# Hybrid transformer layer: two FFNs, windowed attention and gated state-space mixing

A Trainium2 kernel in Tile, and a series of changes to it. Each change is traced through the code, then its result is given.

The kernel runs a gated feed-forward block with layer norm, a mixing block that combines sliding-window attention with a chunked state-space scan, an output projection with layer norm, and a second feed-forward block, for 512 tokens in four chunks of 128. Most matrix products split each fp32 operand into a high and a low `F32R` part and issue three matmuls; weights stream from HBM through the `raw`, `wh` and `wl` tags of `wp`. PSUM is shared through two tags of four one-bank tiles each, `acc` for long accumulations and `sm` for transposes, scores, short products and the first half of `down`. ScalarE and VectorE evacuate PSUM, GpSimd does masks, powers and some elementwise work, and `weave` interleaves the attention and scan generators between the large matmuls. Semaphores come from dependencies tracked on tiles, and a tile's slot is released once all its accessors are done.

## The inputs

The reference program's inputs, by name, type and shape:

~~~text
x: float32 [1, 512, 1024]
ffn1_w_gate: float32 [1, 1024, 2816]
ffn1_w_up: float32 [1, 1024, 2816]
ffn1_w_down: float32 [1, 2816, 1024]
ln1_g: float32 [1, 1024]
ln1_b: float32 [1, 1024]
w_in: float32 [1, 1024, 8736]
conv_w: float32 [1, 4, 3072]
conv_b: float32 [1, 3072]
dt_bias: float32 [1, 32]
a_log: float32 [1, 32]
d_skip: float32 [1, 32]
ssm_norm_w: float32 [1, 2048]
sinks: float32 [1, 16]
w_attn_branch: float32 [1, 1024, 1024]
w_ssm_branch: float32 [1, 2048, 1024]
w_out: float32 [1, 1024, 1024]
ln2_g: float32 [1, 1024]
ln2_b: float32 [1, 1024]
ffn2_w_gate: float32 [1, 1024, 2816]
ffn2_w_up: float32 [1, 1024, 2816]
ffn2_w_down: float32 [1, 2816, 1024]
ln3_g: float32 [1, 1024]
ln3_b: float32 [1, 1024]
~~~

## The kernel

This version passes the check below.

~~~python
import math
from contextlib import ExitStack
import concourse.bass as bass
import concourse.tile as tile
from concourse import mybir
from concourse._compat import with_exitstack
from concourse.masks import make_identity
F32 = mybir.dt.float32
F32R = mybir.dt.float32r
AF = mybir.ActivationFunctionType
ALU = mybir.AluOpType
P = 128
NT = 4
SEQ = 512
DM = 1024
DFF = 2816
NFF = DFF // P
NKV = 4
HD = 64
NG = 4
HPG = 8
NH = 32
OFF_K = 1024
OFF_V = 1280
OFF_Z = 1536
OFF_XBC = 3584
OFF_DT = 6656
OFF_GA = 6688
OFF_GS = 7712
ALPHA = 2.0 ** 0.25
LN_EPS = 1e-5
RMS_EPS = 1e-5
MASKED = -3.0e38
@with_exitstack
def hybrid_layer(
    ctx: ExitStack,
    tc: tile.TileContext,
    x, f1g, f1u, f1d, ln1g, ln1b, w_in, conv_w, conv_b, dt_bias, a_log, d_skip, norm_w, sinks,
    w_attn, w_ssm, w_out, ln2g, ln2b, f2g, f2u, f2d, ln3g, ln3b, out,
):
    nc = tc.nc
    x, out = x[0], out[0]
    f1g, f1u, f1d, f2g, f2u, f2d = (w[0] for w in (f1g, f1u, f1d, f2g, f2u, f2d))
    w_in, w_attn, w_ssm, w_out = (w[0] for w in (w_in, w_attn, w_ssm, w_out))
    keep = ctx.enter_context(tc.tile_pool(name="keep", bufs=1))
    wp = ctx.enter_context(tc.tile_pool(name="wp", bufs=4))
    psum = ctx.enter_context(tc.tile_pool(name="psum", bufs=4, space=bass.MemoryType.PSUM))
    dram = ctx.enter_context(tc.tile_pool(name="dram", bufs=1, space=bass.MemoryType.DRAM))
    def acc(name="acc"):
        return psum.tile([P, 512], F32, tag="acc", name=name)
    def sm(name="sm"):
        return psum.tile([P, 512], F32, tag="sm", name=name)
    def f(ap):
        return ap.bitcast(F32)
    heads = keep.tile([P, 3, NH], F32, name="heads")
    dtB, aB, dB = (heads[:, i] for i in range(3))
    ident = keep.tile([P, P], F32, name="ident")
    make_identity(nc, ident)
    ones = keep.tile([P, P], F32, name="ones")
    nc.vector.memset(ones, 1.0)
    upper = keep.tile([P, P], F32, name="upper")
    nc.gpsimd.affine_select(upper, ones, [[1, P]], ALU.is_ge, 0.0, base=0, channel_multiplier=-1)
    lower = keep.tile([P, P], F32, name="lower")
    nc.gpsimd.affine_select(lower, ones, [[-1, P]], ALU.is_gt, 0.0, base=0, channel_multiplier=1)
    lower_r = keep.tile([P, P], F32R, name="lower_r")
    nc.vector.tensor_copy(lower_r, lower)
    quarter = keep.tile([P, P], F32, name="quarter")
    nc.vector.tensor_scalar_mul(quarter, upper, 0.25)
    band = keep.tile([P, 2, P], F32, name="band")
    nc.vector.memset(band, 0.0)
    nc.gpsimd.affine_select(band[:, 0], band[:, 0], [[1, P]], ALU.is_gt, MASKED, base=0, channel_multiplier=-1)
    nc.gpsimd.affine_select(band[:, 1], band[:, 1], [[-1, P]], ALU.is_ge, MASKED, base=0, channel_multiplier=1)
    cols = keep.tile([P, 128], F32, name="cols")
    mhalf = cols[:, 120:124]
    nc.vector.memset(mhalf, -0.5)
    xT = keep.tile([P, 8, 2, SEQ], F32R, name="xT")
    x1d = dram.tile([SEQ, DM], F32, name="x1d")
    x2d = dram.tile([SEQ, DM], F32, name="x2d")
    m1d = dram.tile([8, P, SEQ], F32, name="m1d")
    gad = dram.tile([8, P, SEQ], F32, name="gad")
    gsd = dram.tile([8, P, SEQ], F32, name="gsd")
    def split_w(raw, n, shape, pool=None, own=0):
        h = (pool or wp).tile([P, 1024], F32R, tag="wh", name="wh", bufs=own or 4)
        l = (pool or wp).tile([P, 1024], F32R, tag="wl", name="wl", bufs=own or 4)
        nc.scalar.copy(h[:, :n], raw[:, :n])
        nc.vector.tensor_tensor(l[:, :n], raw[:, :n], f(h[:, :n]), ALU.subtract)
        a = shape[0]
        return (h[:, :n].rearrange("p (a b) -> p a b", a=a), l[:, :n].rearrange("p (a b) -> p a b", a=a))
    def fetch_w(*srcs):
        raw = wp.tile([P, 1024], F32, tag="raw", name="raw", bufs=3)
        a = srcs[0].shape[1]
        b = sum(s.shape[2] for s in srcs)
        rv = raw[:, :a * b].rearrange("p (a b) -> p a b", a=a)
        at = 0
        for s in srcs:
            nc.sync.dma_start(rv[:, :, at:at + s.shape[2]], s)
            at += s.shape[2]
        return raw, a * b, (a, b)
    def load_w(*srcs, pool=None, own=0):
        return split_w(*fetch_w(*srcs), pool=pool, own=own)
    def wcols(w, r0, nk, c0, n):
        return w[r0:r0 + nk * P, c0:c0 + n].rearrange("(k p) c -> p k c", p=P)
    cur = {}
    def mm3(ps, lh, ll, rh, rl, start, stop):
        nc.tensor.matmul(ps, lh, rh, start=start, stop=False)
        nc.tensor.matmul(ps, lh, rl, start=False, stop=False)
        cur["mm"] = nc.tensor.matmul(ps, ll, rh, start=False, stop=stop)
    def gemm_T(w, act, kk, col=0, ps=None, tok=slice(0, SEQ)):
        ps = ps or acc()
        wh, wl = w
        n = len(kk)
        for i, k in enumerate(kk):
            mm3(ps[:, tok], wh[:, i, col:col + P], wl[:, i, col:col + P], act[:, k, 0, tok], act[:, k, 1, tok], i == 0, i == n - 1)
        return ps
    def row_bcast(pool, vec, n, name):
        t = pool.tile([P, n], F32, name=name)
        nc.gpsimd.dma_start(t, vec.partition_broadcast(P))
        return t
    def split_act(dst, ps):
        a = nc.scalar.copy(dst[0], ps)
        b = nc.vector.tensor_tensor(dst[1], ps, f(dst[0]), ALU.subtract)
        return a.ins, b.ins
    def to_xT(t, b, r):
        ps = sm()
        for j in range(4):
            nc.tensor.transpose(ps[:, j * P:(j + 1) * P], r[:, j * P:(j + 1) * P], ident)
        d = xT[:, 4 * b:4 * b + 4]
        split_act((d[:, :, 0, t * P:(t + 1) * P], d[:, :, 1, t * P:(t + 1) * P]), ps.rearrange("p (j t) -> p j t", j=4))
    def norm_scale(sts, t, st, eps):
        mv = sts[:, 64 + 16 * t:80 + 16 * t]
        nc.vector.bn_aggr(mv[:, 0:2], st)
        nc.vector.tensor_scalar_add(mv[:, 2:3], mv[:, 1:2], eps)
        nc.gpsimd.tensor_tensor(mv[:, 3:4], mv[:, 2:3], mhalf[:, 0:1], ALU.pow)
        return mv[:, 0:1], mv[:, 3:4]
    def down(act, w, n_k, tail, own, scale, res, pool, gB, bB, eps, then):
        pss = [[None] * NT, [None] * NT]
        n2 = n_k // 2
        def mms(half, kk, w2, t):
            for j in range(2):
                k = 2 * kk + j
                tok = slice(t * P, (t + 1) * P)
                ps = pss[half][t]
                mm3(ps, act[:, k, 0, tok], act[:, k, 1, tok], w2[0][:, j], w2[1][:, j], k == 0, k == n_k - 1)
        tw = pool
        rs = []
        sts = pool.tile([P, P], F32, name="sts")
        for t in range(NT):
            r = pool.tile([P, DM], F32, name="r", bufs=4)
            nc.gpsimd.dma_start(r, res[t * P:(t + 1) * P, :])
            rs.append((r, sts[:, 16 * t:16 * t + 12].rearrange("p (a b) -> p a b", a=2)))
        def residual(half, t):
            r, st = rs[t]
            hs = slice(half * 512, half * 512 + 512)
            nc.vector.scalar_tensor_tensor(r[:, hs], pss[half][t], scale, r[:, hs], ALU.mult, ALU.add)
            nc.vector.bn_stats(st[:, half], r[:, hs])
        for half in range(2):
            pss[half] = [(sm if half == 0 else acc)(f"dn{half}{t}") for t in range(NT)]
            n_tail = tail if half == 1 else 0
            for kk in range(n2 - n_tail):
                w2 = load_w(wcols(w, kk * 256, 2, half * 512, 512))
                for t in range(NT):
                    mms(half, kk, w2, t)
            if half == 0:
                for t in range(NT):
                    residual(0, t)
        ws = [load_w(wcols(w, kk * 256, 2, 512, 512), pool=tw if i < own else None, own=own if i < own else 0)
              for i, kk in enumerate(range(n2 - tail, n2))]
        for t in range(NT):
            for i, w2 in enumerate(ws):
                mms(1, n2 - tail + i, w2, t)
            residual(1, t)
            r, st = rs[t]
            mu, rstd = norm_scale(sts, t, st, eps)
            for half in range(2):
                hs = slice(half * 512, half * 512 + 512)
                nc.vector.scalar_tensor_tensor(r[:, hs], r[:, hs], mu, gB[:, hs], ALU.subtract, ALU.mult)
                nc.vector.scalar_tensor_tensor(r[:, hs], r[:, hs], rstd, bB[:, hs], ALU.mult, ALU.add)
                then(t, half, r[:, hs])
    def ffn(wg, wu, wd, g, b, res, then, early=0, first=(), aside=None):
        with tc.tile_pool(name="ffn", bufs=1) as pool:
            gB = row_bcast(pool, g[0], DM, "gB")
            bB = row_bcast(pool, b[0], DM, "bB")
            hT = pool.tile([P, NFF, 2, SEQ], F32R, name="hT")
            pairs = {}
            def gate_up(i, toks):
                if i not in pairs:
                    ws = first if first and i == 0 else [load_w(wcols(w, 0, 8, i * P, P)) for w in (wg, wu)]
                    pairs[i] = [(w2, acc()) for w2 in ws]
                for w2, ps in pairs[i]:
                    gemm_T(w2, xT, range(8), ps=ps, tok=toks)
            for i in range(NFF):
                if early and i == 0:
                    for j in range(1):
                        gate_up(j, slice(0, early * P))
                gate_up(i, slice(early * P, SEQ) if early and i < 1 else slice(0, SEQ))
                pg, pu = (ps for _, ps in pairs.pop(i))
                t = pool.tile([P, SEQ], F32, tag="t", name="t", bufs=3)
                ins = nc.scalar.activation(t, pg, AF.Tanh, scale=0.5).ins
                if aside and i == 4:
                    aside(pool, ins)
                nc.vector.scalar_tensor_tensor(t, t, 1.0, pg, ALU.add, ALU.mult)
                nc.vector.tensor_tensor(t, t, pu, ALU.mult)
                split_act((hT[:, i, 0], hT[:, i, 1]), t)
            down(hT, wd, NFF, 4, 1, 0.25 / ALPHA, res, pool, gB, bB, LN_EPS / ALPHA ** 2, then)
    nc.scalar.activation(mhalf[:, 1:2], mhalf[:, 0:1], AF.Tanh)
    with tc.tile_pool(name="start", bufs=1) as pool:
        raw = fetch_w(wcols(f1g, 0, 8, 0, P))
        rs = []
        for k in range(8):
            rs.append(pool.tile([P, NT, P], F32, name="r0", bufs=8))
            nc.sync.dma_start(rs[k], x[:, k * P:(k + 1) * P].rearrange("(t p) c -> p t c", p=P))
        raw2 = fetch_w(wcols(f1u, 0, 8, 0, P))
        first = [split_w(*raw)]
        for k in range(8):
            ps = sm()
            for t in range(NT):
                nc.tensor.transpose(ps[:, t * P:(t + 1) * P], rs[k][:, t], ident)
            a, b = split_act((xT[:, k, 0], xT[:, k, 1]), ps)
        with tc.issue_after(a), tc.issue_after(b):
            first.append(split_w(*raw2))
    def small_operands(pool, ins):
        rows = pool.tile([P, 2, P], F32, tag="t", name="rows", bufs=3)
        nc.gpsimd.dma_start(rows[:96, 0], conv_w[0].rearrange("w (t p) -> (w t) p", p=P))
        nc.gpsimd.dma_start(rows[:24, 1], conv_b[0].rearrange("(t p) -> t p", p=P))
        for t, v in ((dtB, dt_bias), (aB, a_log), (dB, d_skip)):
            nc.gpsimd.dma_start(t, v[0].partition_broadcast(P))
        ps = sm()
        nc.tensor.transpose(ps[:, :96], rows[:96, 0], ident[:96, :96])
        nc.tensor.transpose(ps[:, 96:120], rows[:24, 1], ident[:24, :24])
        with tc.issue_after(ins):
            nc.scalar.copy(cols[:, :120], ps[:, :120])
            nc.scalar.activation(aB, aB, AF.Exp)
            nc.scalar.mul(aB, aB, -2.0)
            nc.scalar.mul(dB, dB, 0.5)
    def after(d):
        def then(t, half, r):
            nc.sync.dma_start(d[t * P:(t + 1) * P, half * 512:half * 512 + 512], r)
            to_xT(t, half, r)
        return then
    ffn(f1g, f1u, f1d, ln1g, ln1b, x, after(x1d), first=first, aside=small_operands)
    with tc.tile_pool(name="mix", bufs=1) as mix:
        dtv = mix.tile([P, NT, NH], F32, name="dtv")
        cst = {}
        def conv_tile(tl, pool):
            w = load_w(wcols(w_in, 0, 8, OFF_XBC + tl * P, P))
            ps = gemm_T(w, xT, range(8))
            if tl < 16:
                ct = mix.tile([P, SEQ], F32, name="ct", bufs=3)
            else:
                ct = pool.tile([P, SEQ], F32, name="BT" if tl < 20 else "CT")
            nc.scalar.activation(ct, ps, AF.Identity, bias=cols[:, 96 + tl:97 + tl], scale=cols[:, 72 + tl:73 + tl])
            for d in (1, 2, 3):
                i = (3 - d) * 24 + tl
                nc.vector.scalar_tensor_tensor(ct[:, d:], ps[:, :SEQ - d], cols[:, i:i + 1], ct[:, d:], ALU.mult, ALU.add)
            th = mix.tile([P, SEQ], F32, name="th", bufs=2)
            nc.scalar.activation(th, ct, AF.Tanh, scale=0.5)
            nc.vector.scalar_tensor_tensor(ct, th, 1.0, ct, ALU.add, ALU.mult)
            if tl < 16:
                g, i = tl // 4, tl % 4
                if i == 0:
                    cst["x", g] = pool.tile([P, NT, 512], F32, name="xn")
                dst = cst["x", g][:, :, i * P:(i + 1) * P]
            elif tl < 20:
                cst["B", tl - 16] = ct
                cst["Bn", tl - 16] = pool.tile([P, NT, P], F32, name="Bn")
                dst = cst["Bn", tl - 16]
            else:
                cst["C", tl - 20] = ct
                return
            def turn():
                ps = sm()
                for c in range(NT):
                    nc.tensor.transpose(ps[:, c * P:(c + 1) * P], ct[:, c * P:(c + 1) * P], ident)
                nc.scalar.copy(dst, ps.rearrange("p (c n) -> p c n", c=NT))
            return turn
        def z_tiles(g, pool):
            pss = []
            def part(k2):
                if k2 == 0:
                    pss.extend(acc("z") for _ in range(NT))
                w2 = load_w(wcols(w_in, k2 * 256, 2, OFF_Z + g * 512, 512))
                for t in range(NT):
                    tok = slice(t * P, (t + 1) * P)
                    for j in range(2):
                        k = 2 * k2 + j
                        mm3(pss[t], xT[:, k, 0, tok], xT[:, k, 1, tok], w2[0][:, j], w2[1][:, j], k == 0, k == 7)
                if k2 < 3:
                    return
                for t in range(NT):
                    zs = pool.tile([P, 512], F32, name="zs", bufs=4)
                    nc.scalar.activation(zs, pss[t], AF.Tanh, scale=0.5)
                    nc.vector.scalar_tensor_tensor(zs, zs, 1.0, pss[t], ALU.add, ALU.mult)
                    cst["z", g, t] = zs
            return [lambda k2=k2: part(k2) for k2 in range(4)]
        def xbc(g, pool):
            order = [4 * g + i for i in range(4)] + [16 + g, 20 + g]
            return [lambda tl=tl: conv_tile(tl, pool) for tl in order]
        def weave(mains, side=(), steps=0, first=0, free=0):
            side, done, late = iter(side), 0, []
            for i, m in enumerate(mains):
                nxt = m()
                with tc.issue_after(cur["mm"].ins):
                    if len(late) == 2:
                        fn = late.pop(0)
                        if fn:
                            fn()
                    late.append(nxt)
                    while done < steps * (i + 1 - first) // (len(mains) - first - free) and done < steps:
                        next(side, None)
                        done += 1
            for fn in late:
                if fn:
                    fn()
            for _ in side:
                pass
        with tc.tile_pool(name="attn", bufs=1) as ap:
            vs = ap.tile([P, NT, 2, 256], F32R, name="vs")
            kparts = [(0, 3), (3, 3), (6, 2)]
            wv = [load_w(wcols(w_in, k0 * P, n, OFF_V, 256), wcols(w_in, k0 * P, n, OFF_DT, NH)) for k0, n in kparts]
            for t in range(NT):
                ps = acc("vdt")
                tok = slice(t * P, (t + 1) * P)
                for (k0, n), w2 in zip(kparts, wv):
                    for j in range(n):
                        k = k0 + j
                        mm3(ps[:, :288], xT[:, k, 0, tok], xT[:, k, 1, tok], w2[0][:, j], w2[1][:, j], k == 0, k == 7)
                split_act((vs[:, t, 0], vs[:, t, 1]), ps[:, :256])
                nc.vector.tensor_tensor(dtv[:, t], ps[:, 256:288], dtB, ALU.add)
            dth = mix.tile([P, NT, NH], F32, name="dth")
            dA = mix.tile([P, NT, NH], F32, name="dA")
            dAr = mix.tile([P, 2, NT, NH], F32R, name="dAr")
            dec = mix.tile([P, 3, NT, NH], F32, name="dec")
            tmp = ap.tile([P, 4, NT, NH], F32, tag="ta", name="tmp", bufs=2)
            e, s, s2, q = (tmp[:, i] for i in range(4))
            nc.vector.scalar_tensor_tensor(e, dtv, -1.0, dtv, ALU.mult, ALU.max)
            nc.scalar.activation(e, e, AF.Exp, scale=-1.0)
            nc.vector.tensor_scalar_add(s, e, 2.0)
            nc.vector.reciprocal(s, s)
            nc.vector.tensor_tensor(s, s, e, ALU.mult)
            nc.vector.tensor_tensor(s2, s, s, ALU.mult)
            nc.vector.tensor_scalar_mul(q, s2, 1.0 / 17.0)
            for d in (15, 13, 11, 9, 7, 5, 3):
                nc.vector.scalar_tensor_tensor(q, q, 1.0 / d, s2, ALU.add, ALU.mult)
            nc.vector.scalar_tensor_tensor(q, q, 1.0, s, ALU.add, ALU.mult)
            nc.vector.tensor_scalar(dth, dtv, 0.0, 0.5, ALU.max, ALU.mult)
            nc.vector.tensor_tensor(dth, dth, q, ALU.add)
            nc.vector.tensor_tensor(dA, dth, aB.unsqueeze(1).broadcast_to([P, NT, NH]), ALU.mult)
            nc.vector.tensor_copy(dAr[:, 0], dA)
            nc.vector.tensor_tensor(dAr[:, 1], dA, f(dAr[:, 0]), ALU.subtract)
            ps = sm()
            dAf = dA.rearrange("p c h -> p (c h)")
            rows = ap.tile([P, SEQ], F32, tag="ta", name="ta", bufs=2)
            nc.gpsimd.dma_start(rows[:16, :P], norm_w[0].rearrange("(t p) -> t p", p=P))
            for i, m in enumerate((upper, lower, ones)):
                nc.tensor.matmul(ps[:, i * P:(i + 1) * P], m, dAf, start=True, stop=True)
            decf = dec.rearrange("p a c h -> p (a c h)")
            nc.scalar.activation(decf, ps[:, :384], AF.Exp)
            nc.vector.tensor_scalar_mul(dec[:, 0], dec[:, 0], 0.5)
            nc.vector.scalar_tensor_tensor(dec[:, 1], dec[:, 1], 0.5, dth, ALU.mult, ALU.mult)
            kT = ap.tile([P, NKV, 2, SEQ], F32R, name="kT")
            aT = ap.tile([P, 8, 2, SEQ], F32R, name="aT")
            qTs = {}
            def k_tile(i):
                ps = gemm_T(load_w(wcols(w_in, 0, 8, OFF_K + i * P, P)), xT, range(8))
                for j in range(2):
                    s_, o_ = slice(j * 64, j * 64 + 64), slice(64 - j * 64, 128 - j * 64)
                    g = 2 * i + j
                    nc.scalar.copy(kT[s_, g, 0], ps[s_])
                    nc.vector.tensor_tensor(kT[s_, g, 1], ps[s_], f(kT[s_, g, 0]), ALU.subtract)
                    nc.scalar.copy(kT[o_, g, 0], ps[s_])
                    nc.vector.tensor_copy(kT[o_, g, 1], f(kT[s_, g, 1]))
            def q_tile(i):
                g = i // 2
                if i % 2 == 0:
                    qTs[g] = ap.tile([P, 2, 2, SEQ], F32R, name="qT", bufs=2)
                ps = gemm_T(load_w(wcols(w_in, 0, 8, i * P, P)), xT, range(8))
                split_act((qTs[g][:, i % 2, 0], qTs[g][:, i % 2, 1]), ps)
            def attention():
                units = [(g, t) for g in range(NKV) for t in range(NT)]
                st = {}
                smls = ap.tile([P, 4, 8, 4], F32, name="smls")
                sinkB = smls[:, 3].rearrange("p a b -> p (a b)")[:, :16]
                nc.gpsimd.dma_start(sinkB, sinks[0].partition_broadcast(P))
                def scores(u):
                    g, t = u
                    tok = slice(t * P, (t + 1) * P)
                    nk = 1 if t == 0 else 2
                    ks = slice((t + 1 - nk) * P, (t + 1) * P)
                    pr = ap.tile([P, 4, 2 * P], F32, name="pr", bufs=2)
                    s3 = 4 * g + t
                    sml = smls[:, s3 % 3]
                    mx, nm, rs, es, rc = (sml[:, i] for i in range(5))
                    sink = sinkB[:, 4 * g:4 * g + 4]
                    bandv = band.rearrange("p a b -> p (a b)")[:, (2 - nk) * P:]
                    pss = [sm().rearrange("p (a b) -> p a b", a=2) for _ in range(2)]
                    for i in range(2):
                        for hh in range(2):
                            pp = slice(hh * 64, hh * 64 + 64)
                            q_, k_ = qTs[g][pp, i, :, tok], kT[pp, g, :, ks]
                            mm3(pss[hh][:, i, :nk * P], q_[:, 0], q_[:, 1], k_[:, 0], k_[:, 1], True, True)
                    for h in range(4):
                        nc.vector.tensor_tensor_reduce(
                            out=pr[:, h, :nk * P], in0=pss[h % 2][:, h // 2, :nk * P], in1=bandv, op0=ALU.add, op1=ALU.max,
                            scale=1.0, scalar=MASKED, accum_out=mx[:, h:h + 1])
                    nc.vector.scalar_tensor_tensor(nm, mx, 0.125, sink, ALU.mult, ALU.max)
                    nc.vector.tensor_tensor(es, sink, nm, ALU.subtract)
                    nc.vector.tensor_scalar_mul(nm, nm, -1.0)
                    for h in range(4):
                        nc.scalar.activation(pr[:, h, :nk * P], pr[:, h, :nk * P], AF.Exp, bias=nm[:, h:h + 1],
                                             scale=0.125, accum_out=rs[:, h:h + 1])
                    nc.scalar.activation(es, es, AF.Exp)
                    nc.vector.tensor_tensor(rc, rs, es, ALU.add)
                    nc.vector.reciprocal(rc, rc)
                    for h in range(4):
                        nc.vector.tensor_scalar_mul(pr[:, h, :nk * P], pr[:, h, :nk * P], rc[:, h:h + 1])
                    st[u] = (pr, nk)
                def turn(u):
                    pr, nk = st[u]
                    pts = []
                    for b in range(nk):
                        ps = sm()
                        for h in range(4):
                            nc.tensor.transpose(ps[:, h * P:(h + 1) * P], pr[:, h, b * P:(b + 1) * P], ident)
                        pt = ap.tile([P, 2, 4 * P], F32R, name="pt", bufs=3)
                        split_act((pt[:, 0], pt[:, 1]), ps)
                        pts.append(pt)
                    st[u] = pts
                def values(u):
                    g, t = u
                    pts = st.pop(u)
                    ps = sm()
                    nk = len(pts)
                    for b in range(nk):
                        v_ = vs[:, t + 1 - nk + b, :, g * HD:(g + 1) * HD]
                        mm3(ps[:HD], v_[:, 0], v_[:, 1], pts[b][:, 0], pts[b][:, 1], b == 0, b == nk - 1)
                    d = aT[:, 2 * g:2 * g + 2, :, t * P:(t + 1) * P]
                    pv = ps[:HD].rearrange("p (i j q) -> p i j q", i=2, j=2)
                    split_act((d[:HD, :, 0], d[:HD, :, 1]), pv[:, :, 0])
                    odd = ap.tile([HD, 2, P], F32R, name="odd", bufs=2)
                    split_act((odd, d[HD:, :, 1]), pv[:, :, 1])
                    nc.scalar.copy(d[HD:, :, 0], pv[:, :, 1])
                n = len(units)
                for s_ in range(n + 2):
                    if s_ < n:
                        scores(units[s_])
                    if 0 <= s_ - 2 < n:
                        values(units[s_ - 2])
                    if 0 <= s_ - 1 < n:
                        turn(units[s_ - 1])
                    yield
            def gate_tile(j):
                ps = gemm_T(load_w(wcols(w_in, 0, 8, OFF_GA + j * P, P)), xT, range(8))
                ta = ap.tile([P, SEQ], F32, tag="ta", name="ta", bufs=2)
                nc.scalar.activation(ta, ps, AF.Tanh, scale=0.5)
                nc.gpsimd.dma_start(gad[j], ta)
            def y_attn_tile(j):
                ps = gemm_T(load_w(wcols(w_attn, 0, 8, j * P, P)), aT, range(8))
                ta = ap.tile([P, SEQ], F32, tag="ta", name="ta", bufs=2)
                nc.gpsimd.dma_start(ta, gad[j])
                nc.vector.scalar_tensor_tensor(ta, ta, 1.0, ps, ALU.add, ALU.mult)
                nc.gpsimd.dma_start(m1d[j], ta)
            k_tile(0)
            q_tile(0)
            q_tile(1)
            k_tile(1)
            nwc = heads[:, 0]
            ps = sm()
            with tc.issue_after(cur["mm"].ins):
                nc.tensor.transpose(ps[:, :16], rows[:16, :P], ident[:16, :16])
            nc.scalar.copy(nwc[:, :16], ps[:, :16])
            side = attention()
            mains = [lambda i=i: q_tile(i) for i in range(2, 8)] + xbc(0, mix)
            mains += [lambda j=j: gate_tile(j) for j in range(8)]
            weave(mains, side, 18, 0, 2)
            for j in range(8):
                y_attn_tile(j)
        with tc.tile_pool(name="ssd", bufs=1) as sp:
            ysum = sp.tile([P, 8, SEQ], F32, name="ysum")
            def ssd(g):
                uT = sp.tile([P, 4, 2, SEQ], F32R, name="uT", bufs=1)
                cst["u", g] = uT
                xn, BT, CT, Bn = cst["x", g], cst["B", g], cst["C", g], cst["Bn", g]
                hs = slice(g * HPG, (g + 1) * HPG)
                def hb(ap):
                    return ap.unsqueeze(2).broadcast_to([P, HPG, HD])
                def hv(ap):
                    return ap.rearrange("p (h d) -> p h d", h=HPG)
                st = [{} for _ in range(NT)]
                def lead(c):
                    st[c]["ud"] = []
                    for q4 in range(2):
                        ud = sp.tile([P, 2, 4, P], F32R, name="ud", bufs=2)
                        h0 = g * HPG + 4 * q4
                        for i in range(2):
                            nc.gpsimd.tensor_tensor(
                                ud[:, i], upper.unsqueeze(1).broadcast_to([P, 4, P]),
                                f(dAr[:, i, c, h0:h0 + 4]).unsqueeze(2).broadcast_to([P, 4, P]), ALU.mult)
                        st[c]["ud"].append(ud)
                def decays(c):
                    tok = slice(c * P, (c + 1) * P)
                    segs = []
                    for ud in st[c]["ud"]:
                        ps = sm()
                        udv = ud.rearrange("p i h l -> p i (h l)")
                        nc.tensor.matmul(ps, lower_r, udv[:, 0], start=True, stop=False)
                        nc.tensor.matmul(ps, lower_r, udv[:, 1], start=False, stop=True)
                        seg = sp.tile([P, 4, P], F32, name="seg", bufs=4)
                        nc.scalar.activation(seg.rearrange("p h l -> p (h l)"), ps, AF.Exp)
                        segs.append(seg)
                    pcb = sm()
                    nc.tensor.matmul(pcb[:, :P], BT[:, tok], CT[:, tok], start=True, stop=True)
                    cb = sp.tile([P, P], F32, name="cb", bufs=2)
                    nc.vector.tensor_tensor(cb, pcb[:, :P], quarter, ALU.mult)
                    for h in range(HPG):
                        s_, h_ = segs[h // 4][:, h % 4], g * HPG + h
                        nc.vector.scalar_tensor_tensor(s_, s_, dth[:, c, h_:h_ + 1], cb, ALU.mult, ALU.mult)
                    yx = sp.tile([P, 512], F32, name="yx", bufs=2)
                    nc.gpsimd.tensor_tensor(hv(yx), hv(xn[:, c]), hb(dB[:, hs]), ALU.mult)
                    xds = None
                    if c + 1 < NT:
                        xds = sp.tile([P, 512], F32, name="xds", bufs=1)
                        nc.gpsimd.tensor_tensor(hv(xds), hv(xn[:, c]), hb(dec[:, 1, c, hs]), ALU.mult)
                    st[c].update(segs=segs, yx=yx, xds=xds)
                def products(c):
                    tok = slice(c * P, (c + 1) * P)
                    segs, yx, xds = (st[c][k] for k in ("segs", "yx", "xds"))
                    py = sm()
                    for h in range(HPG):
                        nc.tensor.matmul(py[:, h * HD:(h + 1) * HD], segs[h // 4][:, h % 4], xn[:, c, h * HD:(h + 1) * HD],
                                         start=True, stop=True)
                    nc.vector.tensor_tensor(yx, yx, py, ALU.add)
                    if c > 0:
                        prev = st[c]["prev"]
                        po = sm()
                        nc.tensor.matmul(po, CT[:, tok], prev, start=True, stop=True)
                        yo = sp.tile([P, 512], F32, name="yo", bufs=1)
                        nc.vector.tensor_tensor(hv(yo), hv(po), hb(dec[:, 0, c, hs]), ALU.mult)
                        nc.vector.tensor_tensor(yx, yx, yo, ALU.add)
                    if c + 1 < NT:
                        pst = sm()
                        nc.tensor.matmul(pst, Bn[:, c], xds, start=True, stop=True)
                        new = sp.tile([P, 512], F32, name="prev", bufs=2)
                        if c == 0:
                            nc.vector.tensor_copy(new, pst)
                        else:
                            nc.gpsimd.tensor_tensor(hv(new), hv(prev), hb(dec[:, 2, c, hs]), ALU.mult)
                            nc.vector.tensor_tensor(new, new, pst, ALU.add)
                        st[c + 1]["prev"] = new
                    nc.vector.tensor_tensor(yx, yx, cst.pop(("z", g, c)), ALU.mult)
                    rs = sp.tile([P, P], F32, name="rs", bufs=2)
                    sq = sp.tile([P, 512], F32, name="yo", bufs=1)
                    nc.scalar.activation(sq, yx, AF.Square, accum_out=rs[:, 0:1])
                    nc.vector.tensor_scalar(rs[:, 0:1], rs[:, 0:1], 1.0 / 512.0, 4.0 * RMS_EPS, ALU.mult, ALU.add)
                    nc.gpsimd.tensor_tensor(rs[:, 1:2], rs[:, 0:1], mhalf[:, 0:1], ALU.pow)
                    nc.scalar.activation(yx, yx, AF.Copy, scale=rs[:, 1:2])
                def turn(c):
                    tok = slice(c * P, (c + 1) * P)
                    yx = st[c]["yx"]
                    ps = sm()
                    for i in range(4):
                        nc.tensor.transpose(ps[:, i * P:(i + 1) * P], yx[:, i * P:(i + 1) * P], ident)
                    for i in range(4):
                        w_, p_ = nwc[:, 4 * g + i:4 * g + i + 1], ps[:, i * P:(i + 1) * P]
                        nc.scalar.activation(uT[:, i, 0, tok], p_, AF.Copy, scale=w_)
                        nc.vector.scalar_tensor_tensor(uT[:, i, 1, tok], p_, w_, f(uT[:, i, 0, tok]), ALU.mult, ALU.subtract)
                lead(0)
                yield
                for c in range(NT + 1):
                    if c < NT:
                        decays(c)
                        yield
                    if c > 0:
                        turn(c - 1)
                    if c < NT:
                        products(c)
                        if c + 1 < NT:
                            lead(c + 1)
                        yield
            def w_ssm_tiles(g, done):
                def two(j2):
                    w = load_w(wcols(w_ssm, g * 512, 4, j2 * 256, 256))
                    for c in range(2):
                        j = 2 * j2 + c
                        done(j, gemm_T(w, cst["u", g], range(4), c * P))
                return [lambda j2=j2: two(j2) for j2 in range(4)]
            def first(j, ps):
                nc.scalar.copy(ysum[:, j], ps)
            def add(j, ps):
                nc.vector.tensor_tensor(ysum[:, j], ysum[:, j], ps, ALU.add)
            def gs_tile(j):
                ps = gemm_T(load_w(wcols(w_in, 0, 8, OFF_GS + j * P, P)), xT, range(8))
                tg = sp.tile([P, SEQ], F32, name="tg", bufs=1)
                nc.scalar.activation(tg, ps, AF.Tanh, scale=0.5)
                nc.gpsimd.dma_start(gsd[j], tg)
                m1 = sp.tile([P, SEQ], F32, name="m1", bufs=1)
                nc.gpsimd.dma_start(m1, m1d[j])
                nc.vector.scalar_tensor_tensor(ysum[:, j], tg, 1.0, ysum[:, j], ALU.add, ALU.mult)
                nc.vector.tensor_tensor(ysum[:, j], ysum[:, j], m1, ALU.add)
            def last(j, ps):
                t = sp.tile([P, SEQ], F32, name="zs", bufs=4)
                nc.gpsimd.dma_start(t, gsd[j])
                nc.vector.scalar_tensor_tensor(t, t, 1.0, ps, ALU.add, ALU.mult)
                nc.vector.tensor_tensor(t, t, ysum[:, j], ALU.add)
                split_act((xT[:, j, 0], xT[:, j, 1]), t)
            weave(z_tiles(0, sp) + xbc(1, sp) + z_tiles(1, sp), ssd(0), 10, 2, 4)
            weave(w_ssm_tiles(0, first) + xbc(2, mix) + z_tiles(2, sp), ssd(1), 10, 0, 2)
            weave(w_ssm_tiles(1, add) + xbc(3, sp) + z_tiles(3, sp), ssd(2), 10, 0, 2)
            weave(w_ssm_tiles(2, add) + [lambda j=j: gs_tile(j) for j in range(8)], ssd(3), 10, 0, 2)
            for m in w_ssm_tiles(3, last):
                m()
        with tc.tile_pool(name="proj", bufs=1) as pool:
            gB = row_bcast(pool, ln2g[0], DM, "gB2")
            bB = row_bcast(pool, ln2b[0], DM, "bB2")
            down(xT, w_out, 8, 4, 3, 0.5 / ALPHA, x1d, pool, gB, bB, LN_EPS / ALPHA ** 2, after(x2d))
    ffn(f2g, f2u, f2d, ln3g, ln3b, x2d,
        lambda t, half, r: nc.sync.dma_start(out[t * P:(t + 1) * P, half * 512:half * 512 + 512], r), NT - 1)
_INS = ["x", "ffn1_w_gate", "ffn1_w_up", "ffn1_w_down", "ln1_g", "ln1_b", "w_in", "conv_w", "conv_b", "dt_bias", "a_log",
        "d_skip", "ssm_norm_w", "sinks", "w_attn_branch", "w_ssm_branch", "w_out", "ln2_g", "ln2_b", "ffn2_w_gate",
        "ffn2_w_up", "ffn2_w_down", "ln3_g", "ln3_b"]
_OUTS = [((1, 512, 1024), "float32")]
def kernel(**inputs):
    import numpy as _np
    import concourse.bacc as _bacc
    import concourse.tile as _tile
    from concourse import mybir as _mybir
    from concourse.bass_utils import run_bass_kernel_spmd as _run
    nc = _bacc.Bacc("TRN2", target_bir_lowering=False, num_devices=1)
    arrays, args = {}, []
    for name in _INS:
        a = _np.ascontiguousarray(inputs[name])
        arrays[f"in_{name}_dram"] = a
        args.append(nc.dram_tensor(f"in_{name}_dram", a.shape, _mybir.dt.from_np(a.dtype), kind="ExternalInput").ap())
    for i, (shape, dtype) in enumerate(_OUTS):
        dt = _mybir.dt.from_np(_np.dtype(dtype))
        args.append(nc.dram_tensor(f"out_{i}_dram", shape, dt, kind="ExternalOutput").ap())
    with _tile.TileContext(nc) as tc:
        hybrid_layer(tc, *args)
    r = _run(nc, [arrays], core_ids=[0])
    return r.results[0]["out_0_dram"]
~~~

## The check

Each version is built for the chip and then run in the instruction-level simulator with its race detector on. The run must end, and the outputs must be finite and agree with the reference within bounds. A version can fail by a data race (a PSUM bank conflict among them), a semaphore race, a deadlock, NaN or inf, wrong values, a read of memory that it has not written, or a refusal by the build. The simulator fills memory that was never written with NaN and refuses most reads of bytes that still belong to an earlier tile. Tile gives a tile its slot at its first write; tiles of one tag take their slots in the order in which the code first writes them, while other ready work may be reordered; a deadlock over slots is found when the kernel is built.

## Change 1, to the kernel above

~~~diff
--- before.py
+++ after.py
@@ -218,11 +218,15 @@
             a, b = split_act((xT[:, k, 0], xT[:, k, 1]), ps)
         with tc.issue_after(a), tc.issue_after(b):
             first.append(split_w(*raw2))
+    cols = keep.tile([P, 128], F32, name="cols")
+    heads = keep.tile([P, 3, NH], F32, name="heads")
+    dtB, aB, dB = (heads[:, i] for i in range(3))
+    sinkB = keep.tile([P, 16], F32, name="sinkB")
     def small_operands(pool, ins):
         rows = pool.tile([P, 2, P], F32, tag="t", name="rows", bufs=3)
         nc.gpsimd.dma_start(rows[:96, 0], conv_w[0].rearrange("w (t p) -> (w t) p", p=P))
         nc.gpsimd.dma_start(rows[:24, 1], conv_b[0].rearrange("(t p) -> t p", p=P))
-        for t, v in ((dtB, dt_bias), (aB, a_log), (dB, d_skip)):
+        for t, v in ((dtB, dt_bias), (aB, a_log), (dB, d_skip), (sinkB, sinks)):
             nc.gpsimd.dma_start(t, v[0].partition_broadcast(P))
         ps = sm()
         nc.tensor.transpose(ps[:, :96], rows[:96, 0], ident[:96, :96])
@@ -351,6 +355,9 @@
             dAf = dA.rearrange("p c h -> p (c h)")
             rows = ap.tile([P, SEQ], F32, tag="ta", name="ta", bufs=2)
             nc.gpsimd.dma_start(rows[:16, :P], norm_w[0].rearrange("(t p) -> t p", p=P))
+            nc.tensor.transpose(ps[:, 3 * P:3 * P + 16], rows[:16, :P], ident[:16, :16])
+            nwc = heads[:, 0]
+            nc.scalar.copy(nwc[:, :16], ps[:, 3 * P:3 * P + 16])
             for i, m in enumerate((upper, lower, ones)):
                 nc.tensor.matmul(ps[:, i * P:(i + 1) * P], m, dAf, start=True, stop=True)
             decf = dec.rearrange("p a c h -> p (a c h)")
@@ -463,11 +470,6 @@
             q_tile(0)
             q_tile(1)
             k_tile(1)
-            nwc = heads[:, 0]
-            ps = sm()
-            with tc.issue_after(cur["mm"].ins):
-                nc.tensor.transpose(ps[:, :16], rows[:16, :P], ident[:16, :16])
-            nc.scalar.copy(nwc[:, :16], ps[:, :16])
             side = attention()
             mains = [lambda i=i: q_tile(i) for i in range(2, 8)] + xbc(0, mix)
             mains += [lambda j=j: gate_tile(j) for j in range(8)]
~~~

The change allocates `cols` and `heads` from `keep` a second time after the start block, adds a `sinkB` tile loaded in `small_operands`, and moves the `norm_w` transpose into the `ps` tile of the decay matmuls. Two things are to be checked: whether the transposed columns of `ps` reach `nwc` intact beside those matmuls, and whether the second `cols` can get its slot given the uses of `mhalf`.

The transpose writes columns 384 to 399 of `ps`, and the three matmuls write columns 0 to 383, each with `start=True, stop=True`. The copy into `nwc` reads only the former and the `Exp` reads `ps[:, :384]`. Nothing accumulates across them, so the transposed columns arrive intact.

`keep` has `bufs=1`. The first `cols` took its slot at `nc.vector.memset(mhalf, -0.5)`, and `mhalf` stays a view of it, read by every `norm_scale` up to the second `ffn`. `small_operands` sees the rebound name, so `nc.scalar.copy(cols[:, :120], ps[:, :120])` needs that same slot. The first `heads` is never written and holds none.

Until that copy runs, its `ps` keeps one of four `sm` slots. The first `down` wants four: `dn00` to `dn02` take three and `dn03` waits. Pieces 0 to 3 then keep all four `wh` slots for `dn03`, so `dn00` to `dn02` cannot finish their eleven pieces. `down` never reaches `norm_scale`, the old `cols` is never released, and the copy never runs.

Verdict: it deadlocks.

Result: the version deadlocked.

~~~text
DeadlockException: Deadlock detected!
Tile cols_187 (needed by I-532, InstTensorCopy from kernel.py::235) is waiting for a slot of tag 'cols' (without tag= or offset=, a tile's tag is its name) of pool 'keep' (bufs=1); all of that tag's slots are held by cols_90.
Tile wh_1831 (needed by I-1833, InstTensorCopy from kernel.py::85) is waiting for a slot of tag 'wh' (without tag= or offset=, a tile's tag is its name) of pool 'wp' (bufs=4); all of that tag's slots are held by wh_1711, wh_1741, wh_1771, wh_1801.
Tile raw_1919 (needed by I-1920, InstDMACopy from kernel.py::96) is waiting for a slot of tag 'raw' (without tag= or offset=, a tile's tag is its name) of pool 'wp' (bufs=3); all of that tag's slots are held by raw_1829, raw_1859, raw_1889.
[cut]
~~~

## Change 2, to the kernel above

~~~diff
--- before.py
+++ after.py
@@ -52,8 +52,8 @@
         return psum.tile([P, 512], F32, tag="sm", name=name)
     def f(ap):
         return ap.bitcast(F32)
-    heads = keep.tile([P, 3, NH], F32, name="heads")
-    dtB, aB, dB = (heads[:, i] for i in range(3))
+    heads = keep.tile([P, 4, NH], F32, name="heads")
+    dtB, aB, dB, nwc = (heads[:, i] for i in range(4))
     ident = keep.tile([P, P], F32, name="ident")
     make_identity(nc, ident)
     ones = keep.tile([P, P], F32, name="ones")
@@ -222,13 +222,16 @@
         rows = pool.tile([P, 2, P], F32, tag="t", name="rows", bufs=3)
         nc.gpsimd.dma_start(rows[:96, 0], conv_w[0].rearrange("w (t p) -> (w t) p", p=P))
         nc.gpsimd.dma_start(rows[:24, 1], conv_b[0].rearrange("(t p) -> t p", p=P))
+        nc.gpsimd.dma_start(rows[32:48, 1], norm_w[0].rearrange("(t p) -> t p", p=P))
         for t, v in ((dtB, dt_bias), (aB, a_log), (dB, d_skip)):
             nc.gpsimd.dma_start(t, v[0].partition_broadcast(P))
         ps = sm()
         nc.tensor.transpose(ps[:, :96], rows[:96, 0], ident[:96, :96])
         nc.tensor.transpose(ps[:, 96:120], rows[:24, 1], ident[:24, :24])
+        nc.tensor.transpose(ps[:, 128:144], rows[32:48, 1], ident[32:48, 32:48])
         with tc.issue_after(ins):
             nc.scalar.copy(cols[:, :120], ps[:, :120])
+            nc.scalar.copy(nwc[:, :16], ps[:, 128:144])
             nc.scalar.activation(aB, aB, AF.Exp)
             nc.scalar.mul(aB, aB, -2.0)
             nc.scalar.mul(dB, dB, 0.5)
@@ -349,8 +352,6 @@
             nc.vector.tensor_tensor(dAr[:, 1], dA, f(dAr[:, 0]), ALU.subtract)
             ps = sm()
             dAf = dA.rearrange("p c h -> p (c h)")
-            rows = ap.tile([P, SEQ], F32, tag="ta", name="ta", bufs=2)
-            nc.gpsimd.dma_start(rows[:16, :P], norm_w[0].rearrange("(t p) -> t p", p=P))
             for i, m in enumerate((upper, lower, ones)):
                 nc.tensor.matmul(ps[:, i * P:(i + 1) * P], m, dAf, start=True, stop=True)
             decf = dec.rearrange("p a c h -> p (a c h)")
@@ -463,11 +464,6 @@
             q_tile(0)
             q_tile(1)
             k_tile(1)
-            nwc = heads[:, 0]
-            ps = sm()
-            with tc.issue_after(cur["mm"].ins):
-                nc.tensor.transpose(ps[:, :16], rows[:16, :P], ident[:16, :16])
-            nc.scalar.copy(nwc[:, :16], ps[:, :16])
             side = attention()
             mains = [lambda i=i: q_tile(i) for i in range(2, 8)] + xbc(0, mix)
             mains += [lambda j=j: gate_tile(j) for j in range(8)]
~~~

The change loads `norm_w` into partitions 32 to 47 of `rows` in `small_operands`, transposes it there, and keeps it in a fourth block of `heads` named `nwc`. Two things are to be checked: whether the transpose of `rows[32:48, 1]` with `ident[32:48, 32:48]` puts the right values in `ps[:, 128:144]`, and whether `nwc` holds them from that copy until the last `turn` in `ssd`.

`rows[32:48, 1]` and `ident[32:48, 32:48]` both start at partition 32, and that block of `ident` is a 16 by 16 identity, so the arithmetic yields the transposed `norm_w` rows. The output covers all 128 partitions of columns 128 to 143. The transpose just before it contracts `rows[:24, 1]`, from partition 0, into columns 96 to 119 of the same bank.

Contractions of 24 and 16 each fit a 32-row strip, so these are row tiles 0 and 32 of one tiling mode. The Trainium skill, "PSUM — Partial Sum Buffer", states that such writes to one bank and quadrant collide unless software orders them. No access to `ps` by another engine stands between the two, and the later one's wait for its `norm_w` load says nothing of the earlier one's completion. Both may write all four quadrants at once, which is a race.

`nwc` is block 3 of `heads`, while later writes touch only `aB` and `dB`, blocks 1 and 2. Its lifetime holds; the fault is in how it is filled.

Verdict: it fails with a data race.

Result: the version failed with a data race.

~~~text
PsumBankConflict: PSUM bank conflict (core 0): PE WRITE(sm_526) and the earlier PE WRITE(sm_526) both use PSUM bank 0, partitions 0-31, and nothing orders them: the earlier instruction is PE instruction #274 and engine PE is only synchronized with PE instructions through #176. PSUM collision: two Tensor Engine matmuls from different row tiles (stationary operands at SBUF partitions 0 and 32, tiling mode 32x128) write the same PSUM bank quadrant (partitions 0-127 and 0-127) without ordering. The PE array runs different row tiles of one tiling mode concurrently; on trn2 this is NRT error 1004 (PSUM_COLLISION) at 4 or more fp32 columns per matmul and silently wrong sums at 1-2 columns. Order the two with a semaphore wait, or put them on different banks. (neuron-cc's scheduler fences such pairs, in a pass concourse does not run; Tile serializes the accesses to each PSUM bank.)
[cut]
~~~

## Change 3, to the kernel above

~~~diff
--- before.py
+++ after.py
@@ -222,6 +222,7 @@
         rows = pool.tile([P, 2, P], F32, tag="t", name="rows", bufs=3)
         nc.gpsimd.dma_start(rows[:96, 0], conv_w[0].rearrange("w (t p) -> (w t) p", p=P))
         nc.gpsimd.dma_start(rows[:24, 1], conv_b[0].rearrange("(t p) -> t p", p=P))
+        nc.gpsimd.dma_start(rows[32:48, 1], norm_w[0].rearrange("(t p) -> t p", p=P))
         for t, v in ((dtB, dt_bias), (aB, a_log), (dB, d_skip)):
             nc.gpsimd.dma_start(t, v[0].partition_broadcast(P))
         ps = sm()
@@ -351,6 +352,9 @@
             dAf = dA.rearrange("p c h -> p (c h)")
             rows = ap.tile([P, SEQ], F32, tag="ta", name="ta", bufs=2)
             nc.gpsimd.dma_start(rows[:16, :P], norm_w[0].rearrange("(t p) -> t p", p=P))
+            nc.tensor.transpose(ps[:, 3 * P:3 * P + 16], rows[:16, :P], ident[:16, :16])
+            nwc = heads[:, 0]
+            nc.scalar.copy(nwc[:, :16], ps[:, 3 * P:3 * P + 16])
             for i, m in enumerate((upper, lower, ones)):
                 nc.tensor.matmul(ps[:, i * P:(i + 1) * P], m, dAf, start=True, stop=True)
             decf = dec.rearrange("p a c h -> p (a c h)")
@@ -463,11 +467,6 @@
             q_tile(0)
             q_tile(1)
             k_tile(1)
-            nwc = heads[:, 0]
-            ps = sm()
-            with tc.issue_after(cur["mm"].ins):
-                nc.tensor.transpose(ps[:, :16], rows[:16, :P], ident[:16, :16])
-            nc.scalar.copy(nwc[:, :16], ps[:, :16])
             side = attention()
             mains = [lambda i=i: q_tile(i) for i in range(2, 8)] + xbc(0, mix)
             mains += [lambda j=j: gate_tile(j) for j in range(8)]
~~~

The change adds a load of `norm_w` into `rows[32:48, 1]` and moves the transpose and copy that fill `nwc` ahead of the three decay matmuls, in their `ps` tile. Two things are to be checked: whether every read of `dtB` precedes the write of `nwc` over `heads[:, 0]`, and whether `ps[:, 384:400]` and the decay columns each reach their readers intact.

`dtB` is read by one line, `nc.vector.tensor_tensor(dtv[:, t], ps[:, 256:288], dtB, ALU.add)`, four times, in the loop that fills `dtv`. The copy into `nwc` is traced after all four and writes columns 0 to 15 of the same block, so the write-after-read dependency on `heads` makes ScalarE wait for them. The second `ffn` passes no `aside`, so block 0 is not reloaded. Every read of `dtB` comes first.

The transpose fills columns 384 to 399 of `ps` and the matmuls fill 0 to 383, three times 128. The Trainium skill, "PSUM — Partial Sum Buffer", states that a group's first matmul clears written bits over the bank and leaves data alone; each write here is a whole group. The ScalarE copy lies between, so tracked same-bank accesses run transpose, copy, matmuls. `Exp` reads only `ps[:, :384]`.

The added load fills partitions 32 to 47 of block 1. The readers take `rows[:96, 0]` and `rows[:24, 1]`, so it meets none, and `rows` keeps its slot until that load lands.

Verdict: it passes the check.

Result: the version passed the check.

## Change 4, to the kernel above

~~~diff
--- before.py
+++ after.py
@@ -511,22 +511,23 @@
                     nc.tensor.matmul(pcb[:, :P], BT[:, tok], CT[:, tok], start=True, stop=True)
                     cb = sp.tile([P, P], F32, name="cb", bufs=2)
                     nc.vector.tensor_tensor(cb, pcb[:, :P], quarter, ALU.mult)
-                    for h in range(HPG):
-                        s_, h_ = segs[h // 4][:, h % 4], g * HPG + h
-                        nc.vector.scalar_tensor_tensor(s_, s_, dth[:, c, h_:h_ + 1], cb, ALU.mult, ALU.mult)
+                    for seg in segs:
+                        nc.vector.tensor_tensor(seg, seg, cb.unsqueeze(1).broadcast_to([P, 4, P]), ALU.mult)
+                    xdt = sp.tile([P, 512], F32, name="xdt", bufs=2)
+                    nc.vector.tensor_tensor(hv(xdt), hv(xn[:, c]), hb(dth[:, c, hs]), ALU.mult)
                     yx = sp.tile([P, 512], F32, name="yx", bufs=2)
                     nc.gpsimd.tensor_tensor(hv(yx), hv(xn[:, c]), hb(dB[:, hs]), ALU.mult)
                     xds = None
                     if c + 1 < NT:
                         xds = sp.tile([P, 512], F32, name="xds", bufs=1)
-                        nc.gpsimd.tensor_tensor(hv(xds), hv(xn[:, c]), hb(dec[:, 1, c, hs]), ALU.mult)
-                    st[c].update(segs=segs, yx=yx, xds=xds)
+                        nc.gpsimd.tensor_tensor(hv(xds), hv(xdt), hb(dec[:, 1, c, hs]), ALU.mult)
+                    st[c].update(segs=segs, xdt=xdt, yx=yx, xds=xds)
                 def products(c):
                     tok = slice(c * P, (c + 1) * P)
-                    segs, yx, xds = (st[c][k] for k in ("segs", "yx", "xds"))
+                    segs, xdt, yx, xds = (st[c][k] for k in ("segs", "xdt", "yx", "xds"))
                     py = sm()
                     for h in range(HPG):
-                        nc.tensor.matmul(py[:, h * HD:(h + 1) * HD], segs[h // 4][:, h % 4], xn[:, c, h * HD:(h + 1) * HD],
+                        nc.tensor.matmul(py[:, h * HD:(h + 1) * HD], segs[h // 4][:, h % 4], xdt[:, h * HD:(h + 1) * HD],
                                          start=True, stop=True)
                     nc.vector.tensor_tensor(yx, yx, py, ALU.add)
                     if c > 0:
~~~

The change multiplies `seg` by `cb` alone, moves the `dth` factor into a new tile `xdt`, and feeds `xdt` to the `py` matmuls and to `xds`. Two things are to be checked: whether each `xdt` slot keeps its chunk until the matmuls of `products` have read it, and whether `dth` enters both `py` and the state product from `xds` exactly once.

`xdt` has two slots per tag. `decays(c)` writes one; its readers are, for chunks 0 to 2, the `xds` product in `decays(c)`, and for every chunk eight `py` matmuls in `products(c)`. The generator runs `products(c)` before `decays(c + 1)`, and the chunk that reuses a slot is two later, so its first write waits for the release that follows those readers. Each chunk survives until it is read.

`py` multiplies `seg`, now without `dth`, by `xdt`, which is `xn` times `dth`: one factor. For the state, `xds` is `xdt` times `dec[:, 1, c, hs]`. That block was already scaled by `nc.vector.scalar_tensor_tensor(dec[:, 1], dec[:, 1], 0.5, dth, ALU.mult, ALU.mult)`, which the diff leaves in place. `xds` is therefore `xn` times `dth` squared times half the decay.

`pst` multiplies `Bn` by this `xds`, and its result becomes `prev`. Chunk 0 reads no `prev`, so tokens 0 to 127 stay right. Chunks 1 to 3 add `po`, built from the wrong `prev`, so the outputs are wrong from token 128 on.

Verdict: it gives wrong values.

Result: the version gave wrong values.

~~~text
output 0 (1, 512, 1024): relative error 3.558e-02 (under 2e-2 is asked for); farthest at (0, 128, 6): 14.47739028930664 for 3.630950450897217
~~~

## Change 5, on top of change 3

~~~diff
--- before.py
+++ after.py
@@ -218,11 +218,14 @@
             a, b = split_act((xT[:, k, 0], xT[:, k, 1]), ps)
         with tc.issue_after(a), tc.issue_after(b):
             first.append(split_w(*raw2))
+    cols = keep.tile([P, 128], F32, name="cols")
+    heads = keep.tile([P, 3, NH], F32, name="heads")
+    dtB, aB, dB = (heads[:, i] for i in range(3))
+    sinkB = keep.tile([P, 16], F32, name="sinkB")
     def small_operands(pool, ins):
         rows = pool.tile([P, 2, P], F32, tag="t", name="rows", bufs=3)
         nc.gpsimd.dma_start(rows[:96, 0], conv_w[0].rearrange("w (t p) -> (w t) p", p=P))
         nc.gpsimd.dma_start(rows[:24, 1], conv_b[0].rearrange("(t p) -> t p", p=P))
-        nc.gpsimd.dma_start(rows[32:48, 1], norm_w[0].rearrange("(t p) -> t p", p=P))
         for t, v in ((dtB, dt_bias), (aB, a_log), (dB, d_skip)):
             nc.gpsimd.dma_start(t, v[0].partition_broadcast(P))
         ps = sm()
@@ -350,17 +353,11 @@
             nc.vector.tensor_tensor(dAr[:, 1], dA, f(dAr[:, 0]), ALU.subtract)
             ps = sm()
             dAf = dA.rearrange("p c h -> p (c h)")
-            rows = ap.tile([P, SEQ], F32, tag="ta", name="ta", bufs=2)
-            nc.gpsimd.dma_start(rows[:16, :P], norm_w[0].rearrange("(t p) -> t p", p=P))
-            nc.tensor.transpose(ps[:, 3 * P:3 * P + 16], rows[:16, :P], ident[:16, :16])
-            nwc = heads[:, 0]
-            nc.scalar.copy(nwc[:, :16], ps[:, 3 * P:3 * P + 16])
             for i, m in enumerate((upper, lower, ones)):
                 nc.tensor.matmul(ps[:, i * P:(i + 1) * P], m, dAf, start=True, stop=True)
             decf = dec.rearrange("p a c h -> p (a c h)")
             nc.scalar.activation(decf, ps[:, :384], AF.Exp)
-            nc.vector.tensor_scalar_mul(dec[:, 0], dec[:, 0], 0.5)
-            nc.vector.scalar_tensor_tensor(dec[:, 1], dec[:, 1], 0.5, dth, ALU.mult, ALU.mult)
+            nc.vector.tensor_scalar_mul(decf[:, :256], decf[:, :256], 0.5)
             kT = ap.tile([P, NKV, 2, SEQ], F32R, name="kT")
             aT = ap.tile([P, 8, 2, SEQ], F32R, name="aT")
             qTs = {}
@@ -480,6 +477,8 @@
                 cst["u", g] = uT
                 xn, BT, CT, Bn = cst["x", g], cst["B", g], cst["C", g], cst["Bn", g]
                 hs = slice(g * HPG, (g + 1) * HPG)
+                normB = sp.tile([P, 512], F32, name="normB", bufs=1)
+                nc.gpsimd.dma_start(normB, norm_w[0, g * 512:(g + 1) * 512].partition_broadcast(P))
                 def hb(ap):
                     return ap.unsqueeze(2).broadcast_to([P, HPG, HD])
                 def hv(ap):
@@ -510,22 +509,23 @@
                     nc.tensor.matmul(pcb[:, :P], BT[:, tok], CT[:, tok], start=True, stop=True)
                     cb = sp.tile([P, P], F32, name="cb", bufs=2)
                     nc.vector.tensor_tensor(cb, pcb[:, :P], quarter, ALU.mult)
-                    for h in range(HPG):
-                        s_, h_ = segs[h // 4][:, h % 4], g * HPG + h
-                        nc.vector.scalar_tensor_tensor(s_, s_, dth[:, c, h_:h_ + 1], cb, ALU.mult, ALU.mult)
+                    for seg in segs:
+                        nc.vector.tensor_tensor(seg, seg, cb.unsqueeze(1).broadcast_to([P, 4, P]), ALU.mult)
+                    xdt = sp.tile([P, 512], F32, name="xdt", bufs=2)
+                    nc.vector.tensor_tensor(hv(xdt), hv(xn[:, c]), hb(dth[:, c, hs]), ALU.mult)
                     yx = sp.tile([P, 512], F32, name="yx", bufs=2)
                     nc.gpsimd.tensor_tensor(hv(yx), hv(xn[:, c]), hb(dB[:, hs]), ALU.mult)
                     xds = None
                     if c + 1 < NT:
                         xds = sp.tile([P, 512], F32, name="xds", bufs=1)
-                        nc.gpsimd.tensor_tensor(hv(xds), hv(xn[:, c]), hb(dec[:, 1, c, hs]), ALU.mult)
-                    st[c].update(segs=segs, yx=yx, xds=xds)
+                        nc.gpsimd.tensor_tensor(hv(xds), hv(xdt), hb(dec[:, 1, c, hs]), ALU.mult)
+                    st[c].update(segs=segs, xdt=xdt, yx=yx, xds=xds)
                 def products(c):
                     tok = slice(c * P, (c + 1) * P)
-                    segs, yx, xds = (st[c][k] for k in ("segs", "yx", "xds"))
+                    segs, xdt, yx, xds = (st[c][k] for k in ("segs", "xdt", "yx", "xds"))
                     py = sm()
                     for h in range(HPG):
-                        nc.tensor.matmul(py[:, h * HD:(h + 1) * HD], segs[h // 4][:, h % 4], xn[:, c, h * HD:(h + 1) * HD],
+                        nc.tensor.matmul(py[:, h * HD:(h + 1) * HD], segs[h // 4][:, h % 4], xdt[:, h * HD:(h + 1) * HD],
                                          start=True, stop=True)
                     nc.vector.tensor_tensor(yx, yx, py, ALU.add)
                     if c > 0:
@@ -551,17 +551,14 @@
                     nc.scalar.activation(sq, yx, AF.Square, accum_out=rs[:, 0:1])
                     nc.vector.tensor_scalar(rs[:, 0:1], rs[:, 0:1], 1.0 / 512.0, 4.0 * RMS_EPS, ALU.mult, ALU.add)
                     nc.gpsimd.tensor_tensor(rs[:, 1:2], rs[:, 0:1], mhalf[:, 0:1], ALU.pow)
-                    nc.scalar.activation(yx, yx, AF.Copy, scale=rs[:, 1:2])
+                    nc.vector.scalar_tensor_tensor(yx, yx, rs[:, 1:2], normB, ALU.mult, ALU.mult)
                 def turn(c):
                     tok = slice(c * P, (c + 1) * P)
                     yx = st[c]["yx"]
                     ps = sm()
                     for i in range(4):
                         nc.tensor.transpose(ps[:, i * P:(i + 1) * P], yx[:, i * P:(i + 1) * P], ident)
-                    for i in range(4):
-                        w_, p_ = nwc[:, 4 * g + i:4 * g + i + 1], ps[:, i * P:(i + 1) * P]
-                        nc.scalar.activation(uT[:, i, 0, tok], p_, AF.Copy, scale=w_)
-                        nc.vector.scalar_tensor_tensor(uT[:, i, 1, tok], p_, w_, f(uT[:, i, 0, tok]), ALU.mult, ALU.subtract)
+                    split_act((uT[:, :, 0, tok], uT[:, :, 1, tok]), ps.rearrange("p (i t) -> p i t", i=4))
                 lead(0)
                 yield
                 for c in range(NT + 1):
~~~

The change allocates `cols` and `heads` again, adds `sinkB`, replaces `nwc` with a broadcast `normB` applied before the transpose, and moves `dth` from `seg` and `dec` into `xdt`. Two things are to be checked: whether the second `cols` can get its slot in `keep` given the uses of `mhalf`, and whether `dec[:, 1]` and `xdt` together give `xds` each factor once.

The name `cols` is one tag of `keep`, which has `bufs=1`. `nc.vector.memset(mhalf, -0.5)` gave the slot to the first `cols`, and `mhalf` still views it: the `ALU.pow` lines in `norm_scale` and in `products` read it up to the second `ffn`. The second `cols` is first written by `nc.scalar.copy(cols[:, :120], ps[:, :120])`, called from the first `ffn` at `i == 4`. `heads` escapes this, since its first tile is never written.

That copy cannot start, so its `ps` occupies one of four `sm` slots. In the first `down`, `dn00`, `dn01` and `dn02` fill the rest and `dn03` waits. Four weight pieces stay in the four `wh` slots for `dn03`, so the fifth of eleven cannot be split, and no `dn` tile completes. Without them `norm_scale` is never reached, the first `cols` is never freed, and the circle closes.

`decf[:, :256]` spans `dec[:, 0]` and `dec[:, 1]`, now scaled by 0.5 alone, while `xdt` carries `dth`. `xds` would get each factor once.

Verdict: it deadlocks.

Result: the version deadlocked.

~~~text
DeadlockException: Deadlock detected!
Tile cols_187 (needed by I-531, InstTensorCopy from kernel.py::235) is waiting for a slot of tag 'cols' (without tag= or offset=, a tile's tag is its name) of pool 'keep' (bufs=1); all of that tag's slots are held by cols_90.
Tile wh_1830 (needed by I-1832, InstTensorCopy from kernel.py::85) is waiting for a slot of tag 'wh' (without tag= or offset=, a tile's tag is its name) of pool 'wp' (bufs=4); all of that tag's slots are held by wh_1710, wh_1740, wh_1770, wh_1800.
Tile raw_1918 (needed by I-1919, InstDMACopy from kernel.py::96) is waiting for a slot of tag 'raw' (without tag= or offset=, a tile's tag is its name) of pool 'wp' (bufs=3); all of that tag's slots are held by raw_1828, raw_1858, raw_1888.
[cut]
~~~
